# A change to a kernel

A Trainium2 kernel in raw Bass. Each change is traced through the code before it is run; then its result is given, and at the end why.

## The inputs

From the reference program:

~~~python
D_MODEL = 1024
BATCH = 1
SEQ = 512
DEPTH = 2
DEC_BATCH = 8
DEC_SEQ = 16
PAST_LEN = 256
CHUNK = 64
N_HEADS = 8
N_KV_HEADS = 2
HEAD_DIM = 64
GQA_GROUP = N_HEADS // N_KV_HEADS
ATT_WIDTH = N_HEADS * HEAD_DIM
KV_WIDTH = N_KV_HEADS * HEAD_DIM
IDX_HEADS = 8
IDX_DIM = 32
TOPK_MAX = 256
Q_BLOCK = 128
SGU_GROUPS = 4
SGU_CHUNK = 128
SGU_WIDTH = 512
SGU_GDIM = SGU_WIDTH // SGU_GROUPS
N_GROUPS = 4
EXP_PER_GROUP = 8
EXP_TOPK = 2
EXP_HIDDEN = 128
ROPE_THETA = 10000.0
EPS = 1e-6
IN_SPLITS = (ATT_WIDTH, KV_WIDTH, KV_WIDTH, IDX_HEADS * IDX_DIM, IDX_DIM, IDX_HEADS, SGU_WIDTH, SGU_WIDTH, D_MODEL, D_MODEL)
IN_OFFSETS = tuple(int(o) for o in np.cumsum(IN_SPLITS)[:-1])
IN_COLS = int(sum(IN_SPLITS))
kernel_name = 'hybrid_dsa_sgu_hmoe_stream_step'
_drawn_inputs = setup_inputs
def setup_inputs(seed: int = 0) -> dict:
    key = jax.random.key(seed)
    ks = jax.random.split(key, 23)
    def nrm(k, shape, scale):
        return scale * jax.random.normal(k, shape, jnp.float32)
    L, D = DEPTH, D_MODEL
    return {
        'x_prompt': nrm(ks[0], (BATCH, SEQ, D), 1.0),
        'x_sample': nrm(ks[1], (DEC_BATCH, DEC_SEQ, D), 1.0),
        'cache_k': nrm(ks[2], (L, DEC_BATCH, PAST_LEN, N_KV_HEADS, HEAD_DIM), 1.0),
        'cache_v': nrm(ks[3], (L, DEC_BATCH, PAST_LEN, N_KV_HEADS, HEAD_DIM), 1.0),
        'cache_kidx': nrm(ks[4], (L, DEC_BATCH, PAST_LEN, IDX_DIM), 1.0),
        'norm1': 1.0 + nrm(ks[5], (L, D), 0.02),
        'w_in': nrm(ks[6], (L, D, IN_COLS), D ** -0.5),
        'sgu_ln_g': 1.0 + nrm(ks[7], (L, SGU_WIDTH), 0.02),
        'sgu_ln_b': nrm(ks[8], (L, SGU_WIDTH), 0.02),
        'sgu_w': nrm(ks[9], (L, SGU_GROUPS, SGU_CHUNK, SGU_CHUNK), SGU_CHUNK ** -0.5),
        'sgu_b': 1.0 + nrm(ks[10], (L, SGU_GROUPS, SGU_CHUNK), 0.1),
        'w_pa': nrm(ks[11], (L, ATT_WIDTH, D), ATT_WIDTH ** -0.5),
        'w_pb': nrm(ks[12], (L, SGU_WIDTH, D), SGU_WIDTH ** -0.5),
        'w_out': nrm(ks[13], (L, D, D), D ** -0.5),
        'norm2': 1.0 + nrm(ks[14], (L, D), 0.02),
        'w_rg': nrm(ks[15], (L, D, N_GROUPS), D ** -0.5),
        'b_rg': nrm(ks[16], (L, N_GROUPS), 0.01),
        'w_re': nrm(ks[17], (L, D, N_GROUPS * EXP_PER_GROUP), D ** -0.5),
        'b_re': nrm(ks[18], (L, N_GROUPS * EXP_PER_GROUP), 0.01),
        'w_eg': nrm(ks[19], (L, N_GROUPS, EXP_PER_GROUP, D, EXP_HIDDEN), D ** -0.5),
        'w_eu': nrm(ks[20], (L, N_GROUPS, EXP_PER_GROUP, D, EXP_HIDDEN), D ** -0.5),
        'w_ed': nrm(ks[21], (L, N_GROUPS, EXP_PER_GROUP, EXP_HIDDEN, D), EXP_HIDDEN ** -0.5),
        'final_norm': 1.0 + nrm(ks[22], (D,), 0.02),
    }
def setup_inputs(seed=0):
    import zlib
    import numpy as np
    out = dict(_drawn_inputs(seed))
    spreads = {}
    factors = {'sgu_ln_b': 2.982, 'b_rg': 2.946, 'final_norm': 2.816}
    for name, (base, spread) in spreads.items():
        noise = np.random.default_rng([zlib.crc32(name.encode()), seed]).standard_normal(out[name].shape)
        drawn = base * np.exp(spread * noise) if base else spread * noise
        out[name] = jnp.asarray(drawn.astype(out[name].dtype))
    for name, factor in factors.items():
        out[name] = (out[name] * factor).astype(out[name].dtype)
    return out
~~~

## The kernel

This version passes the check below. Parts that the changes do not touch are left out, as marked.

~~~python
from contextlib import ExitStack
import numpy as np
import concourse.bass as bass
from concourse import mybir
F32, I32, U32 = mybir.dt.float32, mybir.dt.int32, mybir.dt.uint32
ALU = mybir.AluOpType
ACT = mybir.ActivationFunctionType
AX = mybir.AxisListType
P = 128
DEPTH, D = 2, 1024
SEQ, STREAMS, FRAMES, PAST = 512, 8, 16, 256
PT = SEQ // P
NT = PT + 1
ROWS = NT * P
KD = D // P
HEADS, KV, HD = 8, 2, 64
GQ = HEADS // KV
IH, ID = 8, 32
# ... lines 19 to 22 left out
ATT_SCALE = HD ** -0.5
COLS = 4136
K0, V0, QI0, KI0, WI0 = 512, 640, 768, 1024, 1056
QKV_W = 1064
KW = (QKV_W - K0) // 2
SK0 = (0, QI0)
Q_REP = 272
U0, VS0, GA0, GB0 = 1064, 1576, 2088, 3112
BLK = 512
TOPK_P, TOPK_S = 128, 68
KEYS = [P * (t + 1) for t in range(PT)] + [PAST + FRAMES]
MB_AT = [sum(KEYS[:t]) for t in range(NT)]
MB_W = sum(KEYS)
NEG = -3.3e38
SEL = -3.4e38
OFF = -1e30
SLOTS = 4
# ... lines 40 to 53 left out
YBUF = 2
AT_TABLE = 1220
AT_OVER = AT_TABLE + 2 * COLS_T
# ... lines 57 to 89 stand in the diff
    ctx = ExitStack()
    with ctx:
        def sb(name, shape):
# ... lines 93 to 98 left out
        qkv = sb("qkv", [P, NT, QKV_W])
        uv = sb("uv", [P, 2, NT, BLK])
        ring = sb("ring", [P, SLOTS, SLOT_W])
# ... lines 102 to 104 left out
        kt = sb("kt", [P, SEQ])
        scr = sb("scr", [P, 2048])
# ... lines 107 to 110 left out
        pair = sb("pair", [P, 4, P])
        own = sb("own", [P, STREAMS])
# ... lines 113 to 120 left out
        more = sb("more", [P, 4096])
        counted = sb("counted", [P, (ALWAYS + 2 * REST) * (EXPERTS + 1)])
        ss, rs = stat[:, 0:5], stat[:, 5:10]
        mx, nmx, den, rden = (stat[:, 60 + PBUF * i:60 + PBUF * (i + 1)] for i in range(4))
        moments = stat[:, 18:28].rearrange("p (t c) -> p t c", c=2)
        lrs = stat[:, 28:33]
# ... lines 127 to 131 left out
        kit = att[:, :, :].rearrange("p a b -> p (a b)")[:, 1024:1536]
        kis = att[:, :, :].rearrange("p a b -> p (a b)")[:, 1536:1536 + 2 * KEYS[PT]].rearrange(
            "p (s k) -> p s k", s=2)
# ... lines 135 to 147 stand in the diff
        relu_b = [scr[:, 512 * i:512 * i + 512] for i in range(4)]
        ln_g, ln_b = (ring[:, SU % SLOTS, 2048 + 512 * i:2560 + 512 * i] for i in range(2))
        xn = [scr[:, 0:1024], scr[:, 1024:2048]]
        sgw_t = [scr[:, 0:512].rearrange("p (g i) -> p g i", g=SG),
                 scr[:, 512:1024].rearrange("p (g i) -> p g i", g=SG)]
# ... lines 153 to 183 left out
        before = scr[:, 1728:1856]
# ... lines 185 to 210 left out
        banks = [ctx.enter_context(nc.psum_tensor(f"bank{i}", [P, BLK], F32)) for i in range(8)]
# ... lines 212 to 225 left out
        x_over, y_over = sem("x_over"), sem("y_over")
        params, ln_loaded, wr_loaded = sem("params"), sem("ln_loaded"), sem("wr_loaded")
        kv_out, sguv_out = sem("kv_out"), sem("sguv_out")
# ... lines 229 to 235 stand in the diff
                 "sw_psum sw_done sg_psum sg_used sgt_psum sgt_done mg_gate mg_proj mg_sig mg_done "
# ... lines 237 to 243 stand in the diff
         sw_psum, sw_done, sg_psum, sg_used, sgt_psum, sgt_done, mg_gate, mg_proj, mg_sig, mg_done,
         mt_psum, mt_done, xo_psum, xo_done, r_psum, r_exp, r_sub, gu_psum, silu_done, h_done,
         xd_out, chosen_ready, count_psum, experts_known, onehot_ready, table_psum, table_ready,
         xin_psum, xin_ready, ht_psum, ht_ready, turn, over_free, over_sent, over_w, y_ready, y_psum, dve_chain, act_chain) = made = [sem(n) for n in names]
# ... lines 248 to 251 left out
        assert [s.num - first.num for s in layer_sems] == list(range(len(layer_sems)))
# ... lines 253 to 263 left out
        def next_layer(eng, key):
            eng.drain().then_inc(arrived, 1)
# ... lines 266 to 282 left out
        def _(sp):
# ... lines 284 to 289 left out
            with sp.Fori(0, DEPTH) as L:
# ... lines 291 to 308 left out
                for u in range(16):
# ... lines 310 to 337 left out
                    elif u == VCU:
                        for hf in range(2):
                            load(u, at(u)[:, 1024 * hf:1024 * hf + 1024].rearrange("p (n c) -> p n c", n=8),
                                 a["cache_v"][L].rearrange("b (t p) g d -> p (b t) (g d)", p=P)[:, 8 * hf:8 * hf + 8, :])
                    elif u == SU:
# ... lines 343 to 348 stand in the diff
                    elif u in PABU:
                        c0 = BLK * PABU.index(u)
                        for g in range(KV):
                            load(u, at(u)[64 * g:64 * g + 64, 0:2048].rearrange("p (j c) -> p j c", j=GQ),
# ... lines 353 to 360 left out
                for e, done in ((3, 13), (4, 14), (5, 14), (6, 15), (7, 15), (8, 16)):
                    sp.wait_ge(unit_done, done)
                    expert(e, EXPERTS * L + e)
                for t in range(NT):
                    sp.wait_ge(xn_ready, NT + t + 1)
                    sp.dma_start(xd[t * P:(t + 1) * P, :], xn2[t]).then_inc(xd_out, 16)
                sp.wait_ge(r_psum, 1)
                expert(9, EXPERTS * L + 9)
                def two_experts(b, rows):
                    sp.wait_ge(gu_psum, b - PLACES // 2 + 1)
# ... lines 371 to 406 left out
        def _(pool):
            def power(dst, src, scale, ready, n, out_sem, w=NT):
                pool.wait_ge(ready, n)
                pool.tensor_scalar(dst, src, scale, EPS, ALU.mult, ALU.add).then_inc(s_pool, 1)
                pool.wait_ge(s_pool, 1)
                pool.sem_clear(s_pool)
                pool.tensor_tensor(dst, dst, half[:, 0:w], ALU.pow).then_inc(out_sem, 1)
# ... lines 414 to 445 left out
            with pool.Fori(0, DEPTH) as L:
# ... lines 447 to 449 left out
                for b in range(STREAMS):
                    q = slice(FRAMES * b, FRAMES * (b + 1))
                    pool.dma_start(sbias[q, 1, :], a["sgu_b"][L][:, 0:FRAMES].rearrange("g i -> i g")).then_inc(params, 16)
                    pool.dma_start(corner[q, :, :], a["sgu_w"][L][:, 0:FRAMES, 0:FRAMES].rearrange("g i j -> i g j")).then_inc(params, 16)
                for t in range(NT):
                    pool.wait_ge(turned_idx, t + 1)
# ... lines 456 to 459 left out
                    pool.tensor_copy(dst.rearrange("p (c d) -> p c d", c=4),
                                     over(qkv[:, t, KI0:KI0 + ID], 4, 1, [P, 4, ID])).then_inc(rep_done, 1)
                for t in range(NT):
                    pool.wait_ge(rope_done, t + 1)
                    for c0, w, n in ((K0, P, 0), (V0, P, 1), (KI0, ID, 2)):
# ... lines 465 to 469 left out
                            dst = dst.rearrange("b t d -> (b t) d") if n == 2 else dst.rearrange("b t g d -> (b t) (g d)")
                        pool.dma_start(dst, qkv[:, t, c0:c0 + w]).then_inc(kv_out, 16)
# ... lines 472 to 502 stand in the diff
                pool.wait_ge(s_psum, NAU)
                pool.dma_start(wr[:, :, 0:NG], a["w_rg"][L].rearrange("(p k) c -> p k c", k=KD)).then_inc(wr_loaded, 16)
                pool.dma_start(wr[:, :, NG:], a["w_re"][L].rearrange("(p k) c -> p k c", k=KD)).then_inc(wr_loaded, 16)
# ... lines 506 to 543 left out
        def _(pe):
            pe.wait_ge(s_ident, 1)
            idm = ident[:, :]
# ... lines 547 to 557 left out
            with pe.Fori(0, DEPTH) as L:
                def unit(u):
                    return ring[:, u % SLOTS, :]
                def wait_unit(u):
                    pe.wait_ge(slot[u % SLOTS], landed(u))
# ... lines 563 to 570 left out
                def proj_job(n):
                    u, t = PROJ_JOBS[n]
                    if t == 0:
                        wait_unit(u)
                    if u == KU:
                        pe.wait_ge(xt_done, 2 * t + 2)
                    if n >= 4:
                        pe.wait_ge(proj_free, n - 3)
                    mm = project(u, t, banks[4 + n % 4][:, 0:width(u)], width(u))
                    mm.then_inc(proj_psum, 1)
                    if t == NT - 1 and u != IU:
                        pe.drain().then_inc(unit_done, 1)
                def fill(n):
                    job, k0, k1 = FILL_AT[n]
                    u, t = PROJ_JOBS[job]
                    if k0 == 0:
                        if t == 0:
                            wait_unit(u)
                        pe.wait_ge(proj_free, job)
                    rhs = unit(u).rearrange("p (k c) -> p k c", k=KD)
                    for k in range(k0, k1):
                        mm = pe.matmul(banks[7][:, :], xt[:, k, t * P:(t + 1) * P], rhs[:, k, :],
                                       start=(k == 0), stop=(k == KD - 1))
                    if k1 == KD:
                        mm.then_inc(proj_psum, 1)
                        if t == NT - 1:
                            pe.drain().then_inc(unit_done, 1)
# ... lines 598 to 644 left out
                for j in range(2):
                    pe.wait_ge(idx_relu, 2 * IH - 3 + j)
# ... lines 647 to 655 left out
                pe.wait_ge(idx_relu, IH * len(IDX_TILES))
                pe.wait_ge(rope_done, PT)
                for t in range(PT):
                    mm = pe.transpose(banks[0][:, t * P:(t + 1) * P], qkv[:, t, K0:K0 + P], idm)
                mm.then_inc(qk_psum, 1)
                for j in range(GQ):
                    for t in range(PT):
# ... lines 663 to 679 stand in the diff
                                mm = pe.transpose(out[:, 256 * s + 128 * h:256 * s + 128 * h + 128],
# ... lines 681 to 748 stand in the diff
                                mm = pe.matmul(o4[:, :, q0:q0 + FRAMES], vc[:, b, h, r],
# ... lines 750 to 770 stand in the diff
                    if m == 0:
                        src = unit(SU)[:, 0:512]
                    else:
                        src = unit(SU)[:, 1024:1536]
# ... lines 775 to 777 left out
                pe.drain().then_inc(unit_done, 1)
                pe.wait_ge(sw_done, 2)
                for t in range(NT):
                    pe.wait_ge(ln_done, 2 * NT + t + 1)
# ... lines 782 to 787 left out
                pe.wait_ge(o_done, NT)
# ... lines 789 to 943 left out
        def _(act):
            def squares(t, junk, done):
                act.activation(junk, x[:, t, :], ACT.Square, accum_out=ss[:, t:t + 1]).then_inc(done, 1)
            def rows(phase, t):
                if phase == 0 and t >= 2:
                    act.wait_ge(xt_psum, 2 * (t - 1))
                act.activation(xn2[t] if phase else xn[t % 2], x[:, t, :], ACT.Copy,
                               scale=rs[:, t:t + 1]).then_inc(xn_ready, 1)
# ... lines 952 to 955 left out
            with act.Fori(0, DEPTH) as L:
                for t in range(NT):
                    rows(0, t)
                def proj_out(n):
                    u, t = PROJ_JOBS[n]
                    act.wait_ge(proj_psum, n + 1)
                    b = banks[4 + n % 4 if n < DENSE_JOBS else 7]
                    if u == QU:
                        ins = act.activation(qkv[:, t, 0:BLK].rearrange("p (j g d) -> p g j d", g=KV, j=GQ),
                                             b[:, :].rearrange("p (g j d) -> p g j d", g=KV, j=GQ), ACT.Copy)
                    elif u == KU:
# ... lines 967 to 974 stand in the diff
                act.wait_ge(kx_psum, 1)
                act.activation(kis[:, :, 0:PAST], banks[0][:, :].rearrange("p (s k) -> p s k", s=2), ACT.Copy).then_inc(kx_done, 1)
                proj_out(2 * NT)
                for i, dst in enumerate((kit, qit[:, 0, :], qit[:, 1, :])):
                    act.wait_ge(kx_psum, i + 2)
                    act.activation(dst, banks[1 + i][:, :], ACT.Copy).then_inc(kx_done, 1)
                act.wait_ge(kx_psum, 5)
                for c in range(4):
                    r = slice(ID * c, ID * c + ID)
                    src = banks[0][r, 0:P].rearrange("p (s q) -> p s q", s=2)[:, :, FRAMES * c:FRAMES * c + FRAMES]
# ... lines 985 to 987 left out
                for at, t in enumerate(IDX_TILES):
                    if at >= 2:
                        proj_out(2 * NT + at)
                    for h in range(IH):
                        m = IH * at + h
                        act.wait_ge(idx_psum, m + 1)
                        if m >= 4:
                            act.wait_ge(idx_used, m - 3)
                        act.activation(relu_b[m % 4][:, 0:KEYS[t]], banks[m % 4][:, 0:KEYS[t]], ACT.Relu).then_inc(idx_relu, 1)
                proj_out(2 * NT + 4)
                for i, dst in enumerate([kt[:, :]] + [qt[:, j, :] for j in range(GQ)]):
                    act.wait_ge(qk_psum, i + 1)
# ... lines 1000 to 1051 stand in the diff
                    act.activation(scr[:, 512 * m:512 * m + 512], banks[6 + m][:, :], ACT.Copy).then_inc(sw_done, 1)
                for t in range(NT):
                    act.wait_ge(sgt_psum, t + 1)
                    act.activation(sgt[:, :, t * P:(t + 1) * P],
                                   banks[4 + t % 4][:, :].rearrange("p (g q) -> p g q", g=SG), ACT.Copy).then_inc(sgt_done, 1)
# ... lines 1057 to 1064 left out
                for n in range(2 * NT):
                    t, hf = divmod(n, 2)
                    act.wait_ge(mt_psum, n + 1)
                    act.activation(xt[:, 4 * hf:4 * hf + 4, t * P:(t + 1) * P],
                                   banks[n % 4][:, :].rearrange("p (k q) -> p k q", k=4), ACT.Copy).then_inc(mt_done, 1)
                for t in range(NT):
                    act.wait_ge(xo_done, 2 * t + 2)
                    squares(t, xn2[t], sq_done)
                    act.wait_ge(rs_ready, t + 1)
# ... lines 1074 to 1113 left out
        def _(dve):
            V = nc.vector
            count, last = [0], {}
            def then(ins):
                count[0] += 1
                ins.then_inc(dve_chain, 1)
                dve.wait_ge(dve_chain, count[0])
# ... lines 1121 to 1128 left out
            def rotate(t, c0, heads, d, table):
                h2 = d // 2
                src = qkv[:, t, c0:c0 + heads * d].rearrange("p (h a i) -> p h a i", a=2, i=h2)
# ... lines 1132 to 1142 left out
            def select_round(t, r):
                s, best, k = score(t), bests[t - 1], TOPK_P if t < PT else TOPK_S
                step(t, V.max, best, s)
                if k - 8 * r < 8:
                    step(t, V.memset, best[:, k - 8 * r:8], SEL)
                step(t, V.match_replace, out=s, in_to_replace=best, in_values=s, imm_value=SEL)
                if k - 8 * r <= 8:
                    step(t, V.tensor_scalar, s, s, SEL, OFF, ALU.not_equal, ALU.mult)
            def step(t, make, *args, **kwargs):
# ... lines 1152 to 1168 left out
            def dispatch(L):
# ... lines 1170 to 1198 left out
                src, dst, step = need, scan_a, 1
                while step < EXPERTS:
                    V.tensor_copy(dst[:, 0:step], src[:, 0:step])
                    then(V.tensor_tensor(dst[:, step:], src[:, step:], src[:, :EXPERTS - step], ALU.add))
                    src, dst, step = dst, (scan_b if dst is scan_a else scan_a), 2 * step
# ... lines 1204 to 1238 left out
            with dve.Fori(0, DEPTH) as L:
# ... lines 1240 to 1253 left out
                dve.wait_ge(turned_idx, NT)
                def turn_rows(t):
                    dve.wait_ge(proj_free, 2 * NT + t + 1)
                    rotate(t, 0, HEADS + KV, HD, rope_t[:, t, 0:HD])
                    V.nop().then_inc(rope_done, 1)
# ... lines 1259 to 1272 left out
                turn_rows(3)
                for t in range(1, PT):
                    ins = V.memset(score(t)[0:64, KEYS[t] - 64:], NEG)
# ... lines 1276 to 1281 stand in the diff
                        dve.wait_ge(proj_free, 4 * NT)
                    if what == 0:
                        then(V.bn_stats(bns, uv[:, 1, t, :]))
                    else:
# ... lines 1286 to 1337 stand in the diff
                w4 = sw[:, 0:512].rearrange("p (g j) -> p g j", g=SG)
                low = over(tril[:, :], SG, 1, [P, SG, P])
                V.tensor_tensor(w4, w4, low, ALU.mult).then_inc(swm_ready, 1)
                ws = sw[:, 1024:1536].rearrange("p (g b j) -> p g b j", g=SG, b=STREAMS)
                for g in range(SG):
                    ins = V.tensor_tensor(ws[:, g, :, :], over(corner[:, g, :], STREAMS, 1, [P, STREAMS, FRAMES]),
                                          own[:, :].unsqueeze(2).broadcast_to([P, STREAMS, FRAMES]), ALU.mult)
                then(ins)
# ... lines 1346 to 1351 stand in the diff
                        ins = V.scalar_tensor_tensor(u, banks[t % 4][:, g * P:(g + 1) * P],
                                                     sbias[:, t // PT, g:g + 1], u, ALU.add, ALU.mult)
                    ins.then_inc(sg_used, 1)
                for n in range(2 * NT):
# ... lines 1356 to 1363 left out
                    if n == 2 * NT - 1:
                        dve.wait_ge(rows_sent, 1)
                    V.tensor_tensor(uv[:, c, t, :], t1, t2, ALU.add).then_inc(mg_done, 1)
                def residual(n):
# ... lines 1368 to 1370 left out
                    V.tensor_tensor(xs, xs, banks[5 + n % 3][:, :], ALU.add).then_inc(xo_done, 1)
# ... lines 1372 to 1477 left out
~~~

## The check

Each version is built for the chip and then run in the instruction-level simulator with its race detector on. The run must end, and the outputs must be finite and agree with the reference within bounds. A version can fail by a data race, a semaphore race, a deadlock, NaN or inf, wrong values, a read of memory that it has not written, or a refusal by the build. The simulator fills memory that was never written with NaN and refuses most reads of bytes that still belong to an earlier tile.

## Change 1, to the kernel above

~~~diff
--- before.py
+++ after.py
@@ -57,33 +57,28 @@
 AT_WIDE = AT_OVER + ALWAYS + 2 * REST + 1 + 2 * XBUF
 assert AT_WIDE + 3 * COLS_T <= sum(KEYS)
 NOWHERE = 1e6
-(KU, IU, QU, VU, UU, KCU, VCU, SU) = range(8)
+(KU, IU, QU, KCU, VU, UU, VCU, SU) = range(8)
 GAU, GBU, PABU = (8, 11), (9, 12), (10, 13)
 OUTU = (14, 15)
 IDX_TILES = (1, 2, 3, 4)
 PROJ_JOBS = [(u, t) for u in (KU, IU, QU, VU, UU) for t in range(NT)]
-DENSE_JOBS = 3 * NT + 1
+DENSE_JOBS = 4 * NT
 UNIT_DMAS = {u: 1 for u in range(16)} | {IU: 3, KCU: 4, VCU: 2, PABU[0]: 4, PABU[1]: 4}
 def landed(u):
     return 16 * sum(UNIT_DMAS[v] for v in range(u + 1) if v % SLOTS == u % SLOTS)
 PBUF = 4
-SBANK = (0, 1, 6)
+LBANK = (0, 1, 5, 6)
 PROMPT_UNITS = [(t, j, g) for t in range(PT) for j in range(GQ) for g in range(KV)]
 STREAM_UNITS = [(PT, j, g) for g in range(KV) for j in range(GQ)]
 ATT_UNITS = PROMPT_UNITS + STREAM_UNITS
 NPU, NAU = len(PROMPT_UNITS), len(ATT_UNITS)
-LOOK = 3
-QUERIES_AT = {NPU: 0, NPU + GQ: 1}
-FILL = ([(2 * i + h, DENSE_JOBS + i, 4 * h, 4 * h + 4) for i in range(4) for h in range(2)]
-        + [(8 + 3 * i + h, DENSE_JOBS + 4 + i, 3 * h, min(3 * h + 3, KD)) for i in range(5) for h in range(3)])
-FILL_AT = {n: (job, k0, k1) for n, job, k0, k1 in FILL}
-KEYS_AT = {10: (0, 0), 12: (0, 1), 14: (0, 2), 18: (1, 0), 20: (1, 1), 23: (1, 2)}
-assert FILL[-1][1:] == (5 * NT - 1, 6, KD) and FILL[-1][0] < 23 < NPU - LOOK
-ROUNDS = {1: [3, 3, 3, 3, 2, 2], 2: [2] * 8, 3: [2] * 8, PT: [2, 2, 1, 1, 1, 1, 1]}
-ROUNDS_FROM = {1: 0, 2: 6, 3: 14, PT: 22}
-LN_FROM = 9
-def with_values(n):
-    return n < NPU or (n - NPU) % GQ == GQ - 1
+NPP, NAP = NPU // 2, NAU // 2
+TILE_OF = [ATT_UNITS[2 * p][0] for p in range(NAP)]
+FILL_AT = {3 * i + h: (DENSE_JOBS + i, 3 * h, min(3 * h + 3, KD)) for i in range(NT) for h in range(3)}
+assert max(FILL_AT) < NPP
+ROUNDS = {1: (-2, [16]), 2: (-1, [12, 2, 2]), 3: (2, [2] * 8), PT: (10, [1, 2, 2, 2, 2])}
+def with_values(p):
+    return p < NPP or (p - NPP) % 2 == 1
 def over(ap, n, axis, shape):
     return ap.unsqueeze(axis).broadcast_to(shape)
 def build(nc, a, o):
@@ -135,13 +130,14 @@
         sgt_flat = sgt[:, :, :].rearrange("p a b -> p (a b)")
         qis = sgt_flat[:, 0:2048].rearrange("p (s h q) -> p s h q", s=2, h=IH)
         qt = sgt_flat[:, 0:2048].rearrange("p (j r) -> p j r", j=GQ)
-        qts = sgt_flat[:, 0:2048].rearrange("p (s j q) -> p s j q", s=4, j=GQ)
+        qts = [more[:, 2048 * g:2048 * g + 2048].rearrange("p (s j q) -> p s j q", s=4, j=GQ) for g in range(KV)]
         ki_rep = kt[:, :]
         qis_rep = more[:, 2048:3072].rearrange("p (h c d) -> p h c d", h=IH, c=4)
         kis_rep = more[:, 3072:3200]
         ks_rep = [sgt_flat[:, 2048:2176], sgt_flat[:, 2176:2304]]
         def score(t):
             return mb[:, MB_AT[t]:MB_AT[t] + KEYS[t]]
+        q_rep = [scr[:, 512 * g:512 * g + 512] for g in range(KV)]
         probs = [scr[:, 512 * i:512 * i + 512] for i in range(PBUF)]
         probs_t = [ring[:, VCU % SLOTS, 2048 + 512 * i:2560 + 512 * i] for i in range(PBUF)]
         probs_t4 = ring[:, VCU % SLOTS, 2048:2048 + 512 * PBUF].rearrange("p (j c) -> p j c", j=PBUF)
@@ -229,7 +225,7 @@
         first = sem("arrived")
         arrived = first
         slot = [sem(f"slot{i}") for i in range(SLOTS)]
-        names = ("rden_ready ks_rep_done turned_idx unit_done rows_sent sq_done x_new rs_ready xn_ready "
+        names = ("rden_ready u_ready ks_rep_done turned_idx unit_done rows_sent sq_done x_new rs_ready xn_ready "
                  "xt_psum xt_done proj_psum proj_free rope_done rep_done kx_psum kx_done qis_done idx_psum "
                  "idx_relu idx_used qk_psum qk_done s_psum p_raw p_exp p_ready pt_psum pt_done "
                  "pv_done o_psum o_done ks_psum ks_done qts_done ln_stat ln_rs ln_done swm_ready "
@@ -237,7 +233,7 @@
                  "mt_psum mt_done xo_psum xo_done r_psum r_exp r_sub gu_psum silu_done h_done "
                  "xd_out chosen_ready count_psum experts_known onehot_ready table_psum table_ready "
                  "xin_psum xin_ready ht_psum ht_ready turn over_free over_sent over_w y_ready y_psum dve_chain act_chain").split()
-        (rden_ready, ks_rep_done, turned_idx, unit_done, rows_sent, sq_done, x_new, rs_ready, xn_ready,
+        (rden_ready, u_ready, ks_rep_done, turned_idx, unit_done, rows_sent, sq_done, x_new, rs_ready, xn_ready,
          xt_psum, xt_done, proj_psum, proj_free, rope_done, rep_done, kx_psum, kx_done, qis_done, idx_psum,
          idx_relu, idx_used, qk_psum, qk_done, s_psum, p_raw, p_exp, p_ready, pt_psum, pt_done,
          pv_done, o_psum, o_done, ks_psum, ks_done, qts_done, ln_stat, ln_rs, ln_done, swm_ready,
@@ -343,6 +339,8 @@
                         load(u, at(u)[:, 0:512].rearrange("p (g j) -> p g j", g=SG),
                              a["sgu_w"][L].rearrange("g i j -> i g j"))
                     elif u in GAU:
+                        if u == GAU[1]:
+                            sp.wait_ge(ln_done, 3 * NT)
                         cols(u, GA0 + BLK * GAU.index(u))
                     elif u in GBU:
                         cols(u, GB0 + BLK * GBU.index(u))
@@ -472,31 +470,30 @@
                 pool.wait_ge(unit_done, SU - SLOTS + 1)
                 pool.dma_start(ln_g, a["sgu_ln_g"][L].partition_broadcast(P)).then_inc(ln_loaded, 16)
                 pool.dma_start(ln_b, a["sgu_ln_b"][L].partition_broadcast(P)).then_inc(ln_loaded, 16)
-                pool.wait_ge(qk_psum, 1 + GQ)
+                pool.wait_ge(rope_done, NT)
                 for g in range(KV):
                     c0 = K0 + HD * g
                     pool.tensor_copy(ks_rep[g].rearrange("p (c d) -> p c d", c=2),
                                      over(qkv[:, PT, c0:c0 + HD], 2, 1, [P, 2, HD])).then_inc(ks_rep_done, 1)
+                pool.wait_ge(idx_used, IH * len(IDX_TILES))
                 for g in range(KV):
-                    if g:
-                        power(lrs, moments[:, :, 1], 1.0, ln_stat, 1, ln_rs)
-                        pool.wait_ge(ln_rs, 1)
-                        for step in range(3):
-                            for t in range(NT):
-                                v = uv[:, 1, t, :]
-                                if step == 0:
-                                    ins = pool.tensor_scalar(v, v, moments[:, t, 0:1], lrs[:, t:t + 1], ALU.subtract, ALU.mult)
-                                else:
-                                    pool.wait_ge(ln_done, NT * (step - 1) + t + 1)
-                                    pool.wait_ge(ln_loaded, 32 * L + 32)
-                                    ins = pool.tensor_tensor(v, v, (ln_g, ln_b)[step - 1], (ALU.mult, ALU.add)[step - 1])
-                                ins.then_inc(ln_done, 1)
-                        pool.wait_ge(ln_done, 3 * NT)
-                        pool.dma_start(o[8][L].rearrange("b t c -> (b t) c"), uv[:, 1, PT, :]).then_inc(sguv_out, 16)
-                        pool.wait_ge(ks_psum, 7)
                     q = qkv[:, PT, 0:512].rearrange("p (j g d) -> p j g d", g=KV, j=GQ)[:, :, g, :]
-                    pool.tensor_copy(qkv[:, 0:GQ, Q_REP:Q_REP + P].rearrange("p j (c d) -> p j c d", c=2),
+                    pool.tensor_copy(q_rep[g].rearrange("p (j c d) -> p j c d", j=GQ, c=2),
                                      q.unsqueeze(2).broadcast_to([P, GQ, 2, HD])).then_inc(rep_done, 1)
+                power(lrs, moments[:, :, 1], 1.0, ln_stat, 1, ln_rs)
+                pool.wait_ge(ln_rs, 1)
+                for step in range(3):
+                    for t in range(NT):
+                        v = uv[:, 1, t, :]
+                        if step == 0:
+                            ins = pool.tensor_scalar(v, v, moments[:, t, 0:1], lrs[:, t:t + 1], ALU.subtract, ALU.mult)
+                        else:
+                            pool.wait_ge(ln_done, NT * (step - 1) + t + 1)
+                            pool.wait_ge(ln_loaded, 32 * L + 32)
+                            ins = pool.tensor_tensor(v, v, (ln_g, ln_b)[step - 1], (ALU.mult, ALU.add)[step - 1])
+                        ins.then_inc(ln_done, 1)
+                pool.wait_ge(ln_done, 3 * NT)
+                pool.dma_start(o[8][L].rearrange("b t c -> (b t) c"), uv[:, 1, PT, :]).then_inc(sguv_out, 16)
                 pool.wait_ge(kv_out, 48 * NT * L + 48 * NT)
                 pool.wait_ge(sguv_out, 16 * L + 16)
                 pool.sem_inc(rows_sent, 1)
@@ -663,17 +660,10 @@
                         mm = pe.transpose(banks[1 + j][:, t * P:(t + 1) * P], qkv[:, t, j * P:(j + 1) * P], idm)
                     mm.then_inc(qk_psum, 1)
                 proj_job(3 * NT)
-                pe.wait_ge(proj_free, 3 * NT)
                 pe.wait_ge(qk_done, 1 + GQ)
                 def stream_keys(g, step):
-                    out = banks[4 + g]
-                    if g == 0 and step == 0:
-                        wait_unit(KCU)
-                    if step == 0:
-                        pe.wait_ge(o_done, g + 1)
-                    if g or step:
-                        pe.wait_ge(ks_done, 3 * g + step)
                     if step < 2:
+                        out = banks[2 * g + step]
                         kc = unit(KCU)[:, 0:2048].rearrange("p (h g s c) -> p h g s c", h=2, g=KV, s=4)
                         for s in range(2):
                             for h in range(2):
@@ -681,68 +671,76 @@
                                                   kc[:, h, g, 2 * step + s, :], idm)
                     else:
                         pe.wait_ge(ks_rep_done, g + 1)
-                        mm = pe.transpose(out[:, 0:P], ks_rep[g], idm)
+                        pe.wait_ge(ks_done, g + 1)
+                        mm = pe.transpose(banks[g][:, 0:P], ks_rep[g], idm)
                     mm.then_inc(ks_psum, 1)
-                    if (g, step) == (1, 2):
-                        pe.drain().then_inc(unit_done, 1)
                 def stream_queries(g):
-                    pe.wait_ge(ks_done, 6)
                     pe.wait_ge(rep_done, NT + 1 + g)
-                    if g:
-                        pe.wait_ge(qts_done, 4 * g)
+                    pe.wait_ge(ks_done, 3 + g)
+                    for j in range(GQ):
+                        mm = pe.transpose(banks[2 + g][:, j * P:(j + 1) * P], q_rep[g][:, j * P:(j + 1) * P], idm)
+                    mm.then_inc(ks_psum, 1)
+                wait_unit(KCU)
+                for g in range(KV):
+                    for step in range(2):
+                        stream_keys(g, step)
+                pe.drain().then_inc(unit_done, 1)
+                proj_job(3 * NT + 1)
+                for g in range(KV):
+                    stream_keys(g, 2)
+                for g in range(KV):
+                    stream_queries(g)
+                for n in range(3 * NT + 2, DENSE_JOBS):
+                    proj_job(n)
+                pe.wait_ge(proj_free, DENSE_JOBS - 1)
+                pe.wait_ge(ks_done, 6)
+                def logits(p):
+                    t = TILE_OF[p]
+                    if p >= 2:
+                        pe.wait_ge(p_raw, p - 1)
+                    for n in (2 * p, 2 * p + 1):
+                        t, j, g = ATT_UNITS[n]
+                        out = banks[LBANK[n % 4]][:, 0:KEYS[t]]
+                        if t < PT:
+                            r = slice(HD * g, HD * g + HD)
+                            mm = pe.matmul(out, qt[r, j, t * P:(t + 1) * P], kt[r, 0:KEYS[t]], start=True, stop=True)
+                        else:
+                            for s in range(4):
+                                mm = pe.matmul(out, qts[g][:, s, j, :], qkv[:, s, SK0[g]:SK0[g] + KEYS[t]],
+                                               start=(s == 0), stop=(s == 3))
+                        mm.then_inc(s_psum, 1)
+                def probs_transposes(p):
+                    if p == 0:
+                        pe.wait_ge(qts_done, 2)
+                    for n in (2 * p, 2 * p + 1):
+                        t, j, g = ATT_UNITS[n]
+                        pe.wait_ge(p_ready, n + 1)
+                        if n >= 2:
+                            pe.wait_ge(pt_done, n - 1)
+                        blocks = range(t + 1) if t < PT else (0, 1, 3)
+                        for i, c in enumerate(blocks):
+                            mm = pe.transpose(banks[2 + n % 2][:, i * P:(i + 1) * P],
+                                              probs[n % PBUF][:, c * P:(c + 1) * P], idm)
+                        mm.then_inc(pt_psum, 1)
+                def values(p):
+                    t, j, g = ATT_UNITS[2 * p]
+                    pe.wait_ge(pt_done, 2 * p + 2)
+                    if p and TILE_OF[p - 1] != t or p == NPP + 1:
+                        pe.wait_ge(o_done, t)
+                    if t < PT:
+                        for c in range(t + 1):
+                            for h in range(KV):
+                                r = slice(HD * h, HD * h + HD)
+                                mm = pe.matmul(banks[4][r, j * P:(j + 1) * P], qkv[:, c, V0 + HD * h:V0 + HD * h + HD],
+                                               probs_t[(2 * p + h) % PBUF][:, c * P:(c + 1) * P],
+                                               start=(c == 0), stop=(c == t))
                     else:
-                        pe.wait_ge(proj_free, 5 * NT)
-                    for j in range(GQ):
-                        mm = pe.transpose(banks[7][:, j * P:(j + 1) * P], qkv[:, j, Q_REP:Q_REP + P], idm)
-                    mm.then_inc(ks_psum, 1)
-                def logits(n):
-                    t, j, g = ATT_UNITS[n]
-                    if n in QUERIES_AT:
-                        stream_queries(g)
-                    if n >= len(SBANK):
-                        pe.wait_ge(p_raw, n - len(SBANK) + 1)
-                    out = banks[SBANK[n % len(SBANK)]][:, 0:KEYS[t]]
-                    if t < PT:
                         r = slice(HD * g, HD * g + HD)
-                        mm = pe.matmul(out, qt[r, j, t * P:(t + 1) * P], kt[r, 0:KEYS[t]], start=True, stop=True)
-                    else:
-                        for s in range(4):
-                            if n in QUERIES_AT:
-                                pe.wait_ge(qts_done, 4 * g + s + 1)
-                            mm = pe.matmul(out, qts[:, s, j, :], qkv[:, s, SK0[g]:SK0[g] + KEYS[t]],
-                                           start=(s == 0), stop=(s == 3))
-                    mm.then_inc(s_psum, 1)
-                def probs_transposes(n):
-                    t, j, g = ATT_UNITS[n]
-                    pe.wait_ge(p_ready, n + 1)
-                    if n >= 2:
-                        pe.wait_ge(pt_done, n - 1)
-                    blocks = range(t + 1) if t < PT else (0, 1, 3)
-                    for i, c in enumerate(blocks):
-                        mm = pe.transpose(banks[2 + n % 2][:, i * P:(i + 1) * P],
-                                          probs[n % PBUF][:, c * P:(c + 1) * P], idm)
-                    mm.then_inc(pt_psum, 1)
-                def values(n):
-                    t, j, g = ATT_UNITS[n]
-                    pe.wait_ge(pt_done, n + 1)
-                    if t >= 2 and g == 0 and (t == PT or j == 0):
-                        pe.wait_ge(o_done, t - 1)
-                        if t < PT:
-                            pe.wait_ge(ks_done, 3 * (t - 1))
-                    o_b = banks[4 + t % 2]
-                    v = slice(V0 + HD * g, V0 + HD * g + HD)
-                    r = slice(HD * g, HD * g + HD)
-                    if t < PT:
-                        pt = probs_t[n % PBUF]
-                        for c in range(t + 1):
-                            mm = pe.matmul(o_b[r, j * P:(j + 1) * P], qkv[:, c, v], pt[:, c * P:(c + 1) * P],
-                                           start=(c == 0), stop=(c == t))
-                    else:
-                        if n == NPU + GQ - 1:
+                        if g == 0:
                             wait_unit(VCU)
                         vc = unit(VCU)[:, 0:2048].rearrange("p (b t c) -> p b t c", b=STREAMS, t=2)
-                        o4 = o_b[r, :].rearrange("p (j q) -> p j q", j=GQ)
-                        pe.matmul(o4, qkv[:, PT, v], probs_t4[:, :, 2 * P:3 * P], start=True, stop=False)
+                        o4 = banks[4][r, :].rearrange("p (j q) -> p j q", j=GQ)
+                        pe.matmul(o4, qkv[:, PT, V0 + HD * g:V0 + HD * g + HD], probs_t4[:, :, 2 * P:3 * P], start=True, stop=False)
                         for b in range(STREAMS):
                             for h in range(2):
                                 q0 = FRAMES * b
@@ -750,21 +748,19 @@
                                                probs_t4[:, :, h * P + q0:h * P + q0 + FRAMES], start=False,
                                                stop=(b == STREAMS - 1 and h == 1))
                     mm.then_inc(pv_done, 1)
-                    if n == NAU - 1 or ATT_UNITS[n + 1][0] != t:
+                    if p == NAP - 1 or TILE_OF[p + 1] != t:
                         pe.drain().then_inc(o_psum, 1)
-                for n in range(LOOK):
-                    logits(n)
-                for n in range(NAU):
-                    probs_transposes(n)
-                    if n + LOOK < NAU:
-                        logits(n + LOOK)
-                    if n in FILL_AT:
-                        fill(n)
-                    if n in KEYS_AT:
-                        stream_keys(*KEYS_AT[n])
-                    if n >= 1 and with_values(n - 1):
-                        values(n - 1)
-                values(NAU - 1)
+                logits(0)
+                logits(1)
+                for p in range(NAP):
+                    if p + 2 < NAP:
+                        logits(p + 2)
+                    if p in FILL_AT:
+                        fill(p)
+                    probs_transposes(p)
+                    if p >= 1 and with_values(p - 1):
+                        values(p - 1)
+                values(NAP - 1)
                 pe.drain().then_inc(unit_done, 1)
                 for m in range(2):
                     pe.wait_ge(swm_ready, m + 1)
@@ -967,8 +963,10 @@
                         ins = act.activation(qkv[:, t, K0:K0 + KW], b[:, 0:KW], ACT.Copy)
                     elif u == IU:
                         ins = act.activation(qkv[:, t, K0 + KW:QKV_W], b[:, 0:KW], ACT.Copy)
+                    elif u == VU:
+                        ins = act.activation(uv[:, 1, t, :], b[:, :], ACT.Gelu_apprx_tanh)
                     else:
-                        ins = act.activation(uv[:, (UU, VU).index(u), t, :], b[:, :], ACT.Gelu_apprx_tanh)
+                        ins = act.activation(uv[:, 0, t, :], b[:, :], ACT.Copy)
                     ins.then_inc(proj_free, 1)
                 for n in range(2 * NT):
                     proj_out(n)
@@ -1000,52 +998,68 @@
                     act.activation(dst, banks[i][:, :], ACT.Copy).then_inc(qk_done, 1)
                 proj_out(3 * NT)
                 def stream_keys(g, step):
-                    act.wait_ge(ks_psum, 3 * g + step + 1)
-                    act.wait_ge(kv_out, 48 * NT * L + 48 * NT)
+                    act.wait_ge(ks_psum, 2 * g + step + 1 if step < 2 else 5 + g)
+                    if g == 1 and step == 0:
+                        act.wait_ge(kv_out, 48 * NT * L + 48 * NT)
                     if step < 2:
                         ins = act.activation(qkv[:, 2 * step:2 * step + 2, SK0[g]:SK0[g] + PAST],
-                                             banks[4 + g][:, :].rearrange("p (s k) -> p s k", s=2), ACT.Copy)
+                                             banks[2 * g + step][:, :].rearrange("p (s k) -> p s k", s=2), ACT.Copy)
                     else:
                         for c in range(2):
                             r = slice(HD * c, HD * c + HD)
-                            src = banks[4 + g][r, 0:P].rearrange("p (s q) -> p s q", s=4)[:, :, FRAMES * c:FRAMES * c + FRAMES]
+                            src = banks[g][r, 0:P].rearrange("p (s q) -> p s q", s=4)[:, :, FRAMES * c:FRAMES * c + FRAMES]
                             ins = act.activation(qkv[r, 0:4, SK0[g] + PAST:SK0[g] + PAST + FRAMES], src, ACT.Copy)
                     ins.then_inc(ks_done, 1)
+                stream_keys(0, 0)
+                stream_keys(0, 1)
+                proj_out(3 * NT + 1)
+                stream_keys(1, 0)
+                stream_keys(1, 1)
+                stream_keys(0, 2)
+                stream_keys(1, 2)
+                for n in range(3 * NT + 2, DENSE_JOBS):
+                    proj_out(n)
                 def exps(n):
                     t, k = ATT_UNITS[n][0], n % PBUF
-                    act.wait_ge(p_raw, n + 1)
+                    act.wait_ge(p_raw, n // 2 + 1)
                     act.activation(probs[k][:, 0:KEYS[t]], probs[k][:, 0:KEYS[t]], ACT.Exp,
                                    bias=nmx[:, k:k + 1], scale=ATT_SCALE, accum_out=den[:, k:k + 1]).then_inc(p_exp, 1)
                 def normalise(n):
                     t, k = ATT_UNITS[n][0], n % PBUF
-                    act.wait_ge(rden_ready, n + 1)
+                    act.wait_ge(rden_ready, n // 2 + 1)
                     act.activation(probs[k][:, 0:KEYS[t]], probs[k][:, 0:KEYS[t]], ACT.Copy,
                                    scale=rden[:, k:k + 1]).then_inc(p_ready, 1)
                 def probs_out(n):
                     t = ATT_UNITS[n][0]
                     act.wait_ge(pt_psum, n + 1)
                     if n >= PBUF:
-                        act.wait_ge(pv_done, n - PBUF + 1 if n < NPU + GQ else NPU + 1)
+                        act.wait_ge(pv_done, n // 2 - 1 if n // 2 <= NPP + 1 else NPP + 1)
                     w = KEYS[t] if t < PT else 3 * P
                     act.activation(probs_t[n % PBUF][:, 0:w], banks[2 + n % 2][:, 0:w], ACT.Copy).then_inc(pt_done, 1)
                 def tile_out(t):
                     act.wait_ge(o_psum, t + 1)
                     act.activation(att[:, :, t * P:(t + 1) * P],
-                                   banks[4 + t % 2][:, :].rearrange("p (j q) -> p j q", j=GQ), ACT.Copy).then_inc(o_done, 1)
+                                   banks[4][:, :].rearrange("p (j q) -> p j q", j=GQ), ACT.Copy).then_inc(o_done, 1)
                 exps(0)
-                for n in range(NAU):
-                    if n + 1 < NAU:
-                        exps(n + 1)
-                    normalise(n)
-                    if n >= 1:
-                        probs_out(n - 1)
-                    if n in FILL_AT and FILL_AT[n][2] == KD:
-                        proj_out(FILL_AT[n][0])
-                    if n in KEYS_AT:
-                        stream_keys(*KEYS_AT[n])
-                    if n >= 2 and ATT_UNITS[n - 2][0] != ATT_UNITS[n - 1][0]:
-                        tile_out(ATT_UNITS[n - 2][0])
+                exps(1)
+                for p in range(NAP):
+                    if p - 1 in FILL_AT and FILL_AT[p - 1][2] == KD:
+                        proj_out(FILL_AT[p - 1][0])
+                    if p >= 2 and TILE_OF[p - 2] != TILE_OF[p - 1]:
+                        tile_out(TILE_OF[p - 2])
+                    if p >= 1:
+                        probs_out(2 * p - 2)
+                        probs_out(2 * p - 1)
+                    normalise(2 * p)
+                    normalise(2 * p + 1)
+                    if p + 1 < NAP:
+                        exps(2 * p + 2)
+                        exps(2 * p + 3)
+                probs_out(NAU - 2)
                 probs_out(NAU - 1)
+                act.wait_ge(proj_free, 5 * NT)
+                for t in range(NT):
+                    act.activation(uv[:, 0, t, :], uv[:, 0, t, :], ACT.Gelu_apprx_tanh).then_inc(u_ready, 1)
                 tile_out(PT)
                 for m in range(2):
                     act.wait_ge(sw_psum, m + 1)
@@ -1276,6 +1290,11 @@
                 then(ins)
                 for t in IDX_TILES:
                     last[t] = count[0]
+                def select(t, p):
+                    begin, rounds = ROUNDS[t]
+                    if begin <= p < begin + len(rounds):
+                        for r in range(sum(rounds[:p - begin]), sum(rounds[:p - begin + 1])):
+                            select_round(t, r)
                 def ln_step(i):
                     t, what = divmod(i, 2)
                     if i == 0:
@@ -1286,52 +1305,54 @@
                         then(V.bn_aggr(moments[:, t, :], bns))
                     if i == 2 * NT - 1:
                         V.nop().then_inc(ln_stat, 1)
-                def masked_logits(n):
-                    t = ATT_UNITS[n][0]
-                    if n in QUERIES_AT:
-                        g = QUERIES_AT[n]
-                        dve.wait_ge(ks_psum, 7 + g)
-                        for s in range(4):
-                            V.tensor_tensor(qts[:, s, :, :], banks[7][:, :].rearrange("p (j q) -> p j q", j=GQ),
-                                            over(pair[:, s, :], GQ, 1, [P, GQ, P]), ALU.mult).then_inc(qts_done, 1)
-                    k = n % PBUF
-                    dve.wait_ge(s_psum, n + 1)
-                    if n and ATT_UNITS[n - 1][0] != t:
+                def masked_logits(p):
+                    t, k = TILE_OF[p], 2 * p % PBUF
+                    if p and TILE_OF[p - 1] != t:
                         dve.wait_ge(dve_chain, last[t])
-                    if n >= PBUF:
-                        dve.wait_ge(pt_psum, n - PBUF + 1)
-                    then(V.tensor_tensor_reduce(out=probs[k][:, 0:KEYS[t]], in0=banks[SBANK[n % len(SBANK)]][:, 0:KEYS[t]], in1=score(t),
-                                                scale=1.0, scalar=NEG, op0=ALU.add, op1=ALU.max,
-                                                accum_out=mx[:, k:k + 1]))
-                    V.tensor_scalar(nmx[:, k:k + 1], mx[:, k:k + 1], -ATT_SCALE, None, ALU.mult).then_inc(p_raw, 1)
-                def roots(n):
-                    t = ATT_UNITS[n][0]
-                    k = n % PBUF
-                    dve.wait_ge(p_exp, n + 1)
-                    ins = V.reciprocal(rden[:, k:k + 1], den[:, k:k + 1])
+                    for h in range(2):
+                        n = 2 * p + h
+                        dve.wait_ge(s_psum, n + 1)
+                        if n >= PBUF:
+                            dve.wait_ge(pt_psum, n - PBUF + 1)
+                        ins = V.tensor_tensor_reduce(out=probs[k + h][:, 0:KEYS[t]], in0=banks[LBANK[n % 4]][:, 0:KEYS[t]],
+                                                     in1=score(t), scale=1.0, scalar=NEG, op0=ALU.add, op1=ALU.max,
+                                                     accum_out=mx[:, k + h:k + h + 1])
+                        if h == 0:
+                            ins.then_inc(dve_chain, 1)
+                            count[0] += 1
+                    then(ins)
+                    V.tensor_scalar(nmx[:, k:k + 2], mx[:, k:k + 2], -ATT_SCALE, None, ALU.mult).then_inc(p_raw, 1)
+                def roots(p):
+                    t, k = TILE_OF[p], 2 * p % PBUF
+                    dve.wait_ge(p_exp, 2 * p + 2)
+                    ins = V.reciprocal(rden[:, k:k + 2], den[:, k:k + 2])
                     if t == PT:
                         then(ins)
-                        ins = V.scalar_tensor_tensor(probs[k][:, 3 * P:4 * P].rearrange("p (b i) -> p b i", b=STREAMS),
-                                                     over(probs[k][:, PAST:PAST + FRAMES], STREAMS, 1, [P, STREAMS, FRAMES]),
-                                                     rden[:, k:k + 1],
-                                                     own[:, :].unsqueeze(2).broadcast_to([P, STREAMS, FRAMES]),
-                                                     ALU.mult, ALU.mult)
+                        for h in range(2):
+                            ins = V.scalar_tensor_tensor(probs[k + h][:, 3 * P:4 * P].rearrange("p (b i) -> p b i", b=STREAMS),
+                                                         over(probs[k + h][:, PAST:PAST + FRAMES], STREAMS, 1, [P, STREAMS, FRAMES]),
+                                                         rden[:, k + h:k + h + 1],
+                                                         own[:, :].unsqueeze(2).broadcast_to([P, STREAMS, FRAMES]),
+                                                         ALU.mult, ALU.mult)
                     ins.then_inc(rden_ready, 1)
+                turn_rows(PT)
+                select(1, -2)
+                for g in range(KV):
+                    dve.wait_ge(ks_psum, 7 + g)
+                    for s in range(4):
+                        ins = V.tensor_tensor(qts[g][:, s, :, :], banks[2 + g][:, :].rearrange("p (j q) -> p j q", j=GQ),
+                                              over(pair[:, s, :], GQ, 1, [P, GQ, P]), ALU.mult)
+                    ins.then_inc(qts_done, 1)
+                select(2, -1)
                 masked_logits(0)
-                masked_logits(1)
-                for n in range(NAU):
-                    roots(n)
-                    if n + 2 < NAU:
-                        masked_logits(n + 2)
-                    if n == 0:
-                        turn_rows(PT)
-                    for t in IDX_TILES:
-                        i = n - ROUNDS_FROM[t]
-                        if 0 <= i < len(ROUNDS[t]):
-                            for r in range(sum(ROUNDS[t][:i]), sum(ROUNDS[t][:i + 1])):
-                                select_round(t, r)
-                    if LN_FROM <= n < LN_FROM + 2 * NT:
-                        ln_step(n - LN_FROM)
+                for p in range(NAP):
+                    roots(p)
+                    if p + 1 < NAP:
+                        masked_logits(p + 1)
+                    for t in (2, 3, PT):
+                        select(t, p)
+                    if p < 2 * NT:
+                        ln_step(p)
                 dve.wait_ge(params, 16 * 19 * L + 16 * 19)
                 dve.wait_ge(slot[SU % SLOTS], landed(SU))
                 sw = ring[:, SU % SLOTS, :]
@@ -1346,6 +1367,7 @@
                 ws4 = sw[:, 1024:1536].rearrange("p (g j) -> p g j", g=SG)
                 V.tensor_tensor(ws4, ws4, low, ALU.mult).then_inc(swm_ready, 1)
                 for t in range(NT):
+                    dve.wait_ge(u_ready, t + 1)
                     dve.wait_ge(sg_psum, t + 1)
                     for g in range(SG):
                         u = uv[:, 0, t, g * P:(g + 1) * P]
~~~

### Trace

1. Hunks in order.
 - Constants: KCU becomes unit 3, VU 4, UU 5. DENSE_JOBS goes 16 to 20. LBANK (0,1,5,6) replaces SBANK. FILL_AT, ROUNDS and the pair counts NPP=16, NAP=20 are new.
 - Aliases: qts[g] moves from sgt_flat to more[2048g:]. q_rep is scr[0:1024].
 - Semaphores: u_ready joins both the string and the tuple in the same place.
 - SP: a wait `ln_done, 3*NT` before GAU[1].
 - Pool: the qk_psum wait goes, idx_used 32 comes in, and the layer norm follows both query copies.
 - PE: stream keys and queries are done before attention (banks 0-3), and attention goes by pairs with values in bank 4.
 - ACT: matching order, U as Copy and a late Gelu.
 - DVE: turn_rows(PT), selection and qts come early, and masks go by pairs. A wait on u_ready is added.

2. Ring units, SLOTS 4: KCU is in slot 3, VU slot 0, UU slot 1, VCU slot 2, SU slot 3. The unit_done order on PE is KU, IU, QU, KCU (drain after four stream_keys) =4, VU (job 19) =5, UU (fill p=14) =6, VCU (after values(19)) =7, SU =8. That matches unit numbers. Pool's wait `SU - SLOTS + 1`=4 means KCU is finished, so ln_g and ln_b may land in slot 3. Could GAU[1], unit 11 in slot 3, overwrite ln_g while Pool still reads it, since PE drains SU before waiting ln_done? The new SP wait for 15 closes that: 3 steps of 5 increments. ln_done depends on DVE, Pool and ln_loaded, none of which needs unit 11, so no cycle.

3. Stream keys on PE. Banks 2g+step = 0,1,2,3 previously held qk transposes; `qk_done, 1 + GQ` frees them. Step 2 uses bank g after `ks_done, g + 1`; ACT's order (0,0),(0,1),(1,0),(1,1),(0,2),(1,2) makes count 1 bank 0 and count 2 bank 1. Queries go to bank 2+g after ks_done 3+g, which is (1,0) and (1,1). ks_psum runs 1-4, 5-6, 7-8; ACT waits 2g+step+1 and 5+g, DVE 7+g. These counts agree.

4. Do the ACT writes into qkv destroy live data now that the kv_out wait is only at g=1? For g=0, columns 0:272 of rows 0-3 are written. kv_out DMAs read from 512, 640 and 1024, so they are disjoint. The q rows there were read by PE transposes issued before ks_psum 1; the Trainium skill's tensor page says matmuls complete in program order. For g=1, 768:1040 meets KI0 at 1024, and the wait 48*NT stands before it. Pool's query and key copies read only row PT (4), which is not written.

5. Startup cycle? ACT (1,0) needs kv_out, which needs rope_done 5, which DVE now gives in turn_rows(PT) on proj_free 15, before any wait on ks_psum. Pool then needs unit_done 4; PE reaches that drain with job 15 and KCU only. Job 16 needs proj_free 13. ACT interleaves proj_out(16) after (0,1), and PE issues it after the four key transposes. Pool's idx_used 32 comes from the index phase on DVE, which precedes. No loop.

6. q_rep in scr overlaps relu_b[0] and [1]; the wait idx_used 32 covers the reads as counted per relu tile. Next, probs[0] and probs[1] overwrite q_rep: masked_logits(0) follows DVE's wait for ks_psum 8, which is after both transposes. The copy has 4*2*64=512 columns, which fits.

7. qts fills all 4096 columns of more. Printed residents qis_rep and kis_rep (2048:3200) are read by PE transposes long before ks_psum 7. Aliases of more in omitted lines cannot be seen. rotate's temporaries are left out.

8. PSUM for attention. Jobs 16-19 are in banks 4,5,6,7. `proj_free, DENSE_JOBS - 1`=19 frees 4,5,6; fill's wait for 20 frees bank 7. ks_done 6 frees banks 0 and 1. Does transposing into banks 2/3 collide with DVE's qts read? probs_transposes(0) waits qts_done 2, one increment on each group's last product, in a strict FIFO engine.

9. Pairs. logits(p) waits p_raw p-1, so the same banks' pair p-2 is read: p=2 needs 1, p=19 needs 18. masked_logits p=2 (n=4,5) waits pt_psum 1,2 for probs[0],[1]. ACT exps and normalise use n//2+1. nmx reuse: masked(p+2) follows roots(p+1), i.e. p_exp 2p+4. rden reuse: roots(p) waits for exps(2p+1), which ACT issues after normalise of pair p-1. den reuse: exps(p+2) waits a p_raw issued after roots(p).

10. dve_chain: the h=0 product increments and counts, then `then` counts the second and waits both, so mx[k:k+2] is complete before the scaling. For PT, the reciprocal is waited before the scalar operand is read. The expected number stays consistent.

11. Values and pv_done: p=0..15 give 16, p=17 gives 17, p=19 gives 18. probs_out p=2 waits 1; p=17 waits 16; p=18 and 19 wait 17, exactly the stream g=0 consumer. Bank 4 alone holds all tiles: values(4) waits o_done 1; values(17) waits 4 by `p == NPP + 1`. Are interleaved h groups in one bank harmful? They occupy partitions 0-63 and 64-127, and first_mm clears per bank × quadrant, so neither clears the other; a new j starts only after the older j's sums finish.

12. Trip test, p=5: PE values(4) needs tile_out(0), on ACT at p=5 (TILE_OF[3]≠TILE_OF[4]), which needs values(3) at PE p=4. PE's transposes(5) needs normalise(10), later in the same ACT pass, which needs nothing from PE p=5. Fill at p=3 waits proj_free 21, given by proj_out(20) at the start of ACT p=3, and job 20 ended at PE p=2. The last fill, p=14, is drained at ACT p=15. No deadlock.

13. Selection: tile 1 finishes 16 rounds early; tile 2 12+2+2 by p=1 (first used by masked(8) at p=7); tile 3 by p=9 (used at p=11); PT 1+2*4=9 rounds by p=14 (used at p=15), matching 68/8 rounded up. The wait on last[t] at a tile change remains.

14. U path: Copy into uv[:,0], then in-place Gelu after proj_free 25, with u_ready t+1 awaited by DVE before its product. ln_step's wait 20 still covers VU jobs 15-19. LN stats run at p=0..9. After attention, banks 6 and 7 for sw are free through p_ready's dependence on p_raw and on proj_out(24); bank 4 is read by tile_out(PT) before sw_done.

15. No fault appears on the printed lines. The riskiest access is qts over all of more, with hidden aliases; the printed readers are closed by ks_psum 7+g. Next is slot 3's reload, closed by `sp.wait_ge(ln_done, 3 * NT)`. The forecast is a pass.

Verdict before the run: it passes the check (chance of passing: 82 in 100).

### Result

The version passed the check. It also gave the right result on a Trainium2 chip.

## Why change 1 passed

A near version failed with a data race:

~~~text
RaceCondition: Single-core race (core 0)
WRITE(ring) without proper synchronization with prior op READ(ring) which is Pool instruction #95, but this WRITE is only synchronized with Pool instructions through #83. The current op is SDMA packets on HWDGE queue of SP (qSPDynamicHW) engines 0,1,2,3,4,5,6,7,8,9,10,11,12,13,14,15 (#32 on engine 0).
Prior Instruction I-883 :  PL TensorTensor wait:S[ln_loaded]>=R[Pool_tmp_868] out=[dt.float32@uv_set+4608:[[5120, 128], [1, 512]]] in=[dt.float32@uv_set+4608:[[5120, 128], [1, 512]], dt.float32@ring_set+14336:[[16384, 128], [1, 512]]] op=AluOpType.mult  update:S[ln_done]++1
[cut]
~~~

From that version to this one:

~~~diff
--- before.py
+++ after.py
@@ -340,4 +340,6 @@
                              a["sgu_w"][L].rearrange("g i j -> i g j"))
                     elif u in GAU:
+                        if u == GAU[1]:
+                            sp.wait_ge(ln_done, 3 * NT)
                         cols(u, GA0 + BLK * GAU.index(u))
                     elif u in GBU:
~~~

The weakest place is slot 3 of `ring`. `ln_g` and `ln_b` sit there beside SU's weights, and unit 11, `GAU[1]`, reloads that slot. PE drains SU before its own `pe.wait_ge(ln_done, 2 * NT + t + 1)`, so SU's `unit_done` says nothing about Pool's layer norm.

In the kernel before the change, Pool made the second query copy after `pool.wait_ge(ln_done, 3 * NT)`, and PE waited for that copy through `rep_done` before it reached SU. The change puts both copies ahead of the layer norm, so that chain no longer covers it. `sp.wait_ge(ln_done, 3 * NT)` replaces it: 3 steps of 5 increments, 15, all Pool reads done.

The near version lacks only that wait. Its message names an SP-queue write to `ring` against Pool #95, a `mult` reading `ring_set+14336`. With slots of 4096, that is 12288 + 2048, `ln_g`; `uv_set+4608` is t = 4, the last multiply. Pool is ordered only through #83, likely the second query copy. The write is not named by unit; `GAU[1]` is likely, since the added line cures it. The deciding rule is the code's own slot reuse, confirmed by the message. The near version on a chip: not run.

The trace in hindsight. The forecast was right. Step 2 decided it: it asked whether unit 11 could overwrite `ln_g` while Pool reads it, noted that PE drains SU first, and closed it with the SP wait for 15. The near version's race confirms that reasoning. The step did not say what had protected the slot before, namely the query copy placed after the layer norm. Step 7 rested on left-out lines for other aliases of `more`; the pass settles this for the simulator's run, and the chip's right result agrees. The order checks in steps 5, 9 and 12 recount correctly, and the run ended without deadlock.

To carry over. When work on one engine is moved after the instruction whose semaphore other engines wait on, check which buffer reloads relied on that semaphore to cover the moved reads, and look for a new wait on the reads' own counter.
